# A change to a kernel

A Trainium2 kernel in Tile. Each change is traced through the code before it is run; then its result is given, and at the end why.

## The inputs

From the reference program:

~~~python
D_MODEL = 1024
BATCH = 1
SEQ = 1024
DEPTH = 1
CHUNK = 64
D_CONV_A = D_MODEL
KERNEL_A = 31
D_INNER = 2 * D_MODEL
HEAD_DIM_SSM = 64
N_HEADS_SSM = D_INNER // HEAD_DIM_SSM
N_GROUPS = 4
D_STATE = 128
KERNEL_SSM = 4
D_XBC = D_INNER + 2 * N_GROUPS * D_STATE
D_IN_PROJ = 2 * D_CONV_A + D_INNER + D_XBC + N_HEADS_SSM
D_FF = 2816
KERNEL_FFN = 3
N_BRANCH = 2
N_MOD = 6
EPS = 1e-6
EPS_SSM_NORM = 1e-5
kernel_name = "hybrid_conformer_ssd_convffn_block"
_first_inputs = setup_inputs
_narrow_inputs = setup_inputs
~~~

The reference program's inputs, by name, type and shape:

~~~text
x: float32 [1, 1024, 1024]
c: float32 [1, 1024]
w_ada: float32 [1, 1024, 6144]
b_ada: float32 [1, 6144]
norm1_g: float32 [1, 1024]
w_in: float32 [1, 1024, 7200]
conv_a_w: float32 [1, 31, 1024]
conv_a_b: float32 [1, 1024]
ln_a_g: float32 [1, 1024]
ln_a_b: float32 [1, 1024]
w_a_out: float32 [1, 1024, 1024]
b_a_out: float32 [1, 1024]
conv_ssm_w: float32 [1, 4, 3072]
conv_ssm_b: float32 [1, 3072]
dt_bias: float32 [1, 32]
a_log: float32 [1, 32]
d_skip: float32 [1, 32]
ssm_norm_g: float32 [1, 2048]
w_b_out: float32 [1, 2048, 1024]
w_gate: float32 [1, 1024, 2048]
b_gate: float32 [1, 2048]
w_o: float32 [1, 1024, 1024]
norm2_g: float32 [1, 1024]
w_up: float32 [1, 1024, 5632]
conv_ffn_w: float32 [1, 3, 5632]
conv_ffn_b: float32 [1, 5632]
w_down: float32 [1, 2816, 1024]
norm_f_g: float32 [1024]
~~~

## The kernel

This version passes the check below.

~~~python
from contextlib import ExitStack
import concourse.bass as bass
import concourse.tile as tile
from concourse import mybir
from concourse._compat import with_exitstack
F32 = mybir.dt.float32
F32R = mybir.dt.float32r
AF = mybir.ActivationFunctionType
ALU = mybir.AluOpType
AX = mybir.AxisListType
PSUM = bass.MemoryType.PSUM
DRAM = bass.MemoryType.DRAM
P = 128
D = 1024
T = 1024
HT = 512
KD = D // P
NMOD = 6
DI = 2048
NH = 32
NG = 4
HG = NH // NG
HD = 64
CL = 128
NC = T // CL
DFF = 2816
NF = DFF // P
KA = 31
KS = 4
KF = 3
EPS = 1e-6
EPS_SSM = 1e-5
_COLS = [
    ("c", KD), ("b_ada", NMOD * KD), ("norm1_g", KD),
    ("conv_a_w", KD * KA), ("conv_a_b", KD), ("ln_a_g", KD), ("ln_a_b", KD), ("b_a_out", KD),
    ("conv_ssm_w", 24 * KS), ("conv_ssm_b", 24), ("d_skip", 16), ("ssm_norm_g", 16),
    ("b_gate", 16), ("norm2_g", KD), ("conv_ffn_w", 2 * NF * KF), ("conv_ffn_b", 2 * NF),
    ("norm_f_g", KD),
]
_OFF = {}
_n = 0
for _name, _w in _COLS:
    _OFF[_name] = (_n, _w)
    _n += _w
NPAR = _n
@with_exitstack
def block_kernel(ctx: ExitStack, tc: tile.TileContext, xT, par, cst, i2, dtp, w_ada, w_in, w_dt,
                 w_gate, w_a_out, w_b_out, w_o, w_up, w_down, out):
    nc = tc.nc
    V, S, G, PE = nc.vector, nc.scalar, nc.gpsimd, nc.tensor
    cpool = ctx.enter_context(tc.tile_pool(name="cpool", bufs=1))
    hpool = ctx.enter_context(tc.tile_pool(name="hpool", bufs=16))
    wpool = ctx.enter_context(tc.tile_pool(name="wpool", bufs=3))
    xpool = ctx.enter_context(tc.tile_pool(name="xpool", bufs=8))
    tpool = ctx.enter_context(tc.tile_pool(name="tpool", bufs=2))
    dram = ctx.enter_context(tc.tile_pool(name="dram", bufs=1, space=DRAM))
    psd = ctx.enter_context(tc.tile_pool(name="psd", bufs=2, space=PSUM))
    pss = ctx.enter_context(tc.tile_pool(name="pss", bufs=4, space=PSUM))
    def dense_ps(name):
        return psd.tile([P, T], F32, tag="d", name=name)
    def small_ps(name):
        return pss.tile([P, HT], F32, tag="s", name=name)
    def big_tmp(name):
        return tpool.tile([P, T], F32, tag="big", name=name)
    def bc_tile(name):
        return tpool.tile([P, T], F32, tag="bc", name=name, bufs=3)
    def mul(o, a, b):
        V.tensor_tensor(o, a, b, ALU.mult)
    def add(o, a, b):
        V.tensor_tensor(o, a, b, ALU.add)
    def stt(o, a, s, b, op0, op1):
        V.scalar_tensor_tensor(o, a, s, b, op0, op1)
    pars = cpool.tile([P, NPAR], F32, name="pars")
    csts = cpool.tile([P, 3 * P], F32, name="csts")
    i2s = cpool.tile([2 * NH, NH], F32, name="i2s")
    i2r = cpool.tile([2 * NH, NH], F32R, name="i2r")
    dtps = cpool.tile([P, 2, NH], F32, name="dtps")
    half = cpool.tile([P, 8], F32, name="half")
    nc.sync.dma_start(pars, par)
    nc.sync.dma_start(csts, cst)
    nc.sync.dma_start(i2s, i2)
    nc.sync.dma_start(dtps, dtp)
    G.memset(half, -0.5)
    ident, tri, ones = csts[:, 0:P], csts[:, P:2 * P], csts[:, 2 * P:3 * P]
    V.tensor_copy(i2r, i2s)
    def col(name, i=0, n=1):
        o = _OFF[name][0]
        return pars[:, o + i:o + i + n]
    hi_of = {}
    class Weights:
        def __init__(self):
            self.todo = []
            self.ready = []
        def plan(self, ap, tag):
            self.todo.append((ap, tag))
        def fetch(self):
            if not self.todo:
                return
            ap, tag = self.todo.pop(0)
            raw = wpool.tile([P, 1024], F32, tag="raw", name=f"raw_{tag}", bufs=2)
            nc.sync.dma_start(raw, ap)
            whi = wpool.tile([P, 1024], F32R, tag="whi", name=f"whi_{tag}")
            wlo = wpool.tile([P, 1024], F32R, tag="wlo", name=f"wlo_{tag}")
            S.copy(whi, raw)
            V.tensor_tensor(wlo, raw, whi.bitcast(F32), ALU.subtract)
            self.ready.append((tag, whi, wlo))
        def next(self, tag):
            while len(self.ready) < 3 and self.todo:
                self.fetch()
            got, whi, wlo = self.ready.pop(0)
            assert got == tag, (got, tag)
            self.fetch()
            return whi, wlo
    W = Weights()
    for j in (0,):
        W.plan(w_dt, "dt")
    xbc_tile = lambda g: [32 + 4 * g + j for j in range(4)] + [48 + g, 52 + g]
    for g in range(NG):
        if g == 0:
            for m in xbc_tile(0):
                W.plan(w_in[m], f"in{m}")
        if g + 1 < NG:
            for m in xbc_tile(g + 1):
                W.plan(w_in[m], f"in{m}")
        for j in range(4):
            W.plan(w_in[16 + 4 * g + j], f"in{16 + 4 * g + j}")
    for i in range(KD):
        W.plan(w_in[8 + i], f"in{8 + i}")
        W.plan(w_in[i], f"in{i}")
        W.plan(w_gate[2 * i], f"ga{2 * i}")
        W.plan(w_gate[2 * i + 1], f"ga{2 * i + 1}")
    for hk in range(2):
        for m in range(KD):
            W.plan(w_b_out[hk, m], f"bo{hk}_{m}")
    for m in range(KD):
        W.plan(w_a_out[m], f"ao{m}")
    for th in range(2):
        for m in range(KD):
            W.plan(w_o[m], f"o{th}_{m}")
    groups = [(4 * i, min(4, NF - 4 * i)) for i in range((NF + 3) // 4)]
    after = {}
    for gi, (k0, n) in enumerate(groups):
        after.setdefault(min(k0 + n, NF - 1), []).append(gi)
    boff = 0
    dblocks = {}
    for gi, (k0, n) in enumerate(groups):
        nb = n * D // 1024
        dblocks[gi] = list(range(boff, boff + nb))
        boff += nb
    for i in range(NF):
        W.plan(w_up[i], f"up{i}")
        W.plan(w_up[NF + i], f"up{NF + i}")
        for gi in after.get(i, []):
            for b in dblocks[gi]:
                W.plan(w_down[b], f"dn{b}")
    def dense(ps, w, xs, halves=(0, 1), w0=0, stride=P, first=True, last=True, joint=True):
        whi, wlo = w
        nk = len(xs)
        orders = [halves] if joint else [(h,) for h in halves]
        for hs in orders:
            for k in range(nk):
                a, b = xs[k]
                lh = whi[:, w0 + k * stride:w0 + k * stride + P]
                ll = wlo[:, w0 + k * stride:w0 + k * stride + P]
                for h in hs:
                    sl = slice(h * HT, (h + 1) * HT)
                    PE.matmul(ps[:, sl], lh, a[:, sl], start=first and k == 0, stop=False)
                    PE.matmul(ps[:, sl], lh, b[:, sl], start=False, stop=False)
                for h in hs:
                    sl = slice(h * HT, (h + 1) * HT)
                    PE.matmul(ps[:, sl], ll, a[:, sl], start=False, stop=last and k == nk - 1)
    def split(src, name):
        hi = hpool.tile([P, T], F32R, tag="h", name=f"{name}_hi")
        lo = hpool.tile([P, T], F32R, tag="h", name=f"{name}_lo")
        S.copy(hi, src)
        V.tensor_tensor(lo, src, hi.bitcast(F32), ALU.subtract)
        return hi, lo
    small = ctx.enter_context(tc.tile_pool(name="small", bufs=2))
    def rstd_row(sqs, h, scale, eps, name):
        sl = slice(h * HT, (h + 1) * HT)
        ps = small_ps(f"{name}_sum{h}")
        for i, q in enumerate(sqs):
            PE.matmul(ps, ones, q[:, sl], start=i == 0, stop=i == len(sqs) - 1)
        junk = small.tile([P, 4, P], F32, tag="junk", name=f"{name}_junk{h}", bufs=1)
        idb = ident.unsqueeze(1).broadcast_to([P, 4, P])
        mul(junk, ps.rearrange("p (a b) -> p a b", a=4), idb)
        ms = small.tile([P, 4], F32, tag="ms", name=f"{name}_ms{h}")
        V.tensor_reduce(ms, junk, AX.X, ALU.add)
        V.tensor_scalar(ms, ms, scale, eps, ALU.mult, ALU.add)
        rs = small.tile([P, 4], F32, tag="rs", name=f"{name}_rs{h}")
        G.tensor_tensor(rs, ms, half[:, 0:4], ALU.pow)
        dg = small.tile([P, 4, P], F32, tag="junk", name=f"{name}_dg{h}", bufs=1)
        mul(dg, idb, rs.unsqueeze(2).broadcast_to([P, 4, P]))
        ps2 = small_ps(f"{name}_row{h}")
        PE.matmul(ps2, ones, dg.rearrange("p a b -> p (a b)"), start=True, stop=True)
        return ps2
    mod = cpool.tile([P, NMOD * KD], F32, name="mod")
    sc = cpool.tile([P, KD], F32, name="sc")
    th = cpool.tile([P, KD], F32, name="th")
    S.activation(th, col("c", 0, KD), AF.Tanh, scale=0.5)
    stt(sc, th, 1.0, col("c", 0, KD), ALU.add, ALU.mult)
    V.tensor_scalar(sc, sc, 0.5, None, ALU.mult)
    def halve(name, i, n):
        V.tensor_scalar(col(name, i, n), col(name, i, n), 0.5, None, ALU.mult)
    halve("conv_ssm_w", 0, 24 * KS)
    halve("conv_ssm_b", 0, 24)
    halve("conv_a_w", 0, KD * KA)
    halve("ln_a_g", 0, KD)
    halve("ln_a_b", 0, KD)
    halve("b_gate", 0, 16)
    halve("conv_ffn_w", 0, NF * KF)
    halve("conv_ffn_b", 0, NF)
    def ada(q, engines=None):
        acc = big_tmp(f"ada_acc{q}")
        for k in range(KD):
            raw = wpool.tile([P, 1024], F32, tag="raw", name=f"ada_{q}_{k}", bufs=2)
            nc.sync.dma_start(raw, w_ada[k, :, q * D:(q + 1) * D])
            if k == 0:
                V.tensor_scalar(acc, raw, sc[:, 0:1], None, ALU.mult)
            else:
                stt(acc, raw, sc[:, k:k + 1], acc, ALU.mult, ALU.add)
        for hh in range(2):
            ps = small_ps(f"ada_ps{q}_{hh}")
            for j in range(4):
                PE.transpose(ps[:, j * P:(j + 1) * P], acc[:, (4 * hh + j) * P:(4 * hh + j + 1) * P], ident)
            m = mod[:, q * KD + 4 * hh:q * KD + 4 * hh + 4]
            V.tensor_reduce(m, ps.rearrange("p (a b) -> p a b", a=4), AX.X, ALU.add)
            add(m, m, col("b_ada", q * KD + 4 * hh, 4))
    xs_in = []
    for k in range(KD):
        t = xpool.tile([P, T], F32, tag="x", name=f"xin{k}")
        nc.sync.dma_start(t, xT[k])
        xs_in.append(t)
    ada(1)
    ada(0)
    sqs = []
    for k in range(KD):
        q = bc_tile(f"xsq{k}")
        S.activation(q, xs_in[k], AF.Square)
        sqs.append(q)
    n1 = [small_ps(f"n1_sum{h}") for h in range(2)]
    rows = []
    for k in range(KD):
        for h in range(2):
            PE.matmul(n1[h], ones, sqs[k][:, h * HT:(h + 1) * HT], start=k == 0, stop=k == KD - 1)
    def rstd_from(ps, scale, eps, name):
        junk = small.tile([P, 4, P], F32, tag="junk", name=f"{name}_junk", bufs=1)
        idb = ident.unsqueeze(1).broadcast_to([P, 4, P])
        mul(junk, ps.rearrange("p (a b) -> p a b", a=4), idb)
        ms = small.tile([P, 4], F32, tag="ms", name=f"{name}_ms")
        V.tensor_reduce(ms, junk, AX.X, ALU.add)
        V.tensor_scalar(ms, ms, scale, eps, ALU.mult, ALU.add)
        rs = small.tile([P, 4], F32, tag="rs", name=f"{name}_rs")
        G.tensor_tensor(rs, ms, half[:, 0:4], ALU.pow)
        dg = small.tile([P, 4, P], F32, tag="junk", name=f"{name}_dg", bufs=1)
        mul(dg, idb, rs.unsqueeze(2).broadcast_to([P, 4, P]))
        ps2 = small_ps(f"{name}_row")
        PE.matmul(ps2, ones, dg.rearrange("p a b -> p (a b)"), start=True, stop=True)
        return ps2
    rows = [rstd_from(n1[h], 1.0 / D, EPS, f"n1_{h}") for h in range(2)]
    for k in range(KD):
        for h in range(2):
            sl = slice(h * HT, (h + 1) * HT)
            mul(xs_in[k][:, sl], xs_in[k][:, sl], rows[h])
    A1 = cpool.tile([P, KD], F32, name="A1")
    stt(A1, mod[:, KD:2 * KD], 1.0, col("norm1_g", 0, KD), ALU.add, ALU.mult)
    hs = []
    for k in range(KD):
        hi = hpool.tile([P, T], F32R, tag="h", name=f"h_hi{k}")
        lo = hpool.tile([P, T], F32R, tag="h", name=f"h_lo{k}")
        S.activation(hi, xs_in[k], AF.Identity, scale=A1[:, k:k + 1], bias=mod[:, k:k + 1])
        V.tensor_scalar(xs_in[k], xs_in[k], A1[:, k:k + 1], mod[:, k:k + 1], ALU.mult, ALU.add)
        V.tensor_tensor(lo, xs_in[k], hi.bitcast(F32), ALU.subtract)
        hs.append((hi, lo))
    yd = dram.tile([16, P, T], F32, name="yd")
    gd = dram.tile([16, P, T], F32, name="gd")
    with ExitStack() as sctx:
        sp = sctx.enter_context(tc.tile_pool(name="sp", bufs=2))
        s1 = sctx.enter_context(tc.tile_pool(name="s1", bufs=1))
        ps = dense_ps("dt_ps")
        dense(ps, W.next("dt"), hs)
        dtT = bc_tile("dtT")[0:NH]
        S.copy(dtT, ps[0:NH, :])
        psx = small_ps("dt_tok")
        for c in range(NC):
            PE.transpose(psx[:, c * NH:(c + 1) * NH], dtT[:, c * CL:(c + 1) * CL], ident[0:NH, 0:NH])
        dt = s1.tile([P, NC, NH], F32, name="dt")
        ea = s1.tile([P, NH], F32, name="ea")
        S.activation(ea, dtps[:, 1], AF.Exp)
        tmps = bc_tile("dt_tmp").rearrange("p (n c h) -> p n c h", n=4, c=NC)
        ev, zv, wv, qv = (tmps[:, n] for n in range(4))
        xv = bc_tile("dt_x")[:, 0:NC * NH].rearrange("p (c h) -> p c h", c=NC)
        add(xv, psx[:, 0:NC * NH].rearrange("p (c h) -> p c h", c=NC),
            dtps[:, 0].unsqueeze(1).broadcast_to([P, NC, NH]))
        stt(ev, xv, -1.0, xv, ALU.mult, ALU.max)
        S.activation(ev, ev, AF.Exp, scale=-1.0)
        V.tensor_scalar(zv, ev, 2.0, None, ALU.add)
        V.reciprocal(wv, zv)
        mul(zv, ev, wv)
        mul(wv, zv, zv)
        V.tensor_scalar(qv, wv, 1.0 / 15, None, ALU.mult)
        for n in (13, 11, 9, 7, 5, 3):
            stt(qv, qv, 1.0 / n, wv, ALU.add, ALU.mult)
        stt(qv, qv, 1.0, zv, ALU.add, ALU.mult)
        V.tensor_scalar(xv, xv, 0.0, None, ALU.max)
        stt(dt, qv, 2.0, xv, ALU.mult, ALU.add)
        da = ev
        stt(da, dt, -1.0, ea.unsqueeze(1).broadcast_to([P, NC, NH]), ALU.mult, ALU.mult)
        psa = small_ps("acum_ps")
        daf = da.rearrange("p c h -> p (c h)")
        PE.matmul(psa[:, 0:256], tri, daf, start=True, stop=True)
        PE.matmul(psa[:, 256:512], ones, daf, start=True, stop=True)
        acum = s1.tile([P, NC, NH], F32, name="acum")
        S.copy(acum, psa[:, 0:256].rearrange("p (c h) -> p c h", c=NC))
        cd = s1.tile([P, NC, NH], F32, name="cd")
        S.activation(cd, psa[:, 256:512].rearrange("p (c h) -> p c h", c=NC), AF.Exp)
        dte = s1.tile([P, NC, NH], F32, name="dte")
        V.tensor_tensor(dte, psa[:, 256:512].rearrange("p (c h) -> p c h", c=NC), acum, ALU.subtract)
        S.activation(dte, dte, AF.Exp)
        AH = s1.tile([2 * NH, T], F32R, name="AH")
        for hf in range(2):
            sl = slice(hf * HT, (hf + 1) * HT)
            pst = small_ps(f"acT{hf}")
            for c in range(4):
                PE.transpose(pst[0:NH, c * CL:(c + 1) * CL], acum[:, 4 * hf + c, :], ident)
            S.copy(AH[0:NH, sl], pst[0:NH, :])
            V.tensor_tensor(AH[NH:2 * NH, sl], pst[0:NH, :], AH[0:NH, sl].bitcast(F32), ALU.subtract)
        def xbc(m, dst):
            t = m - 32
            ps = dense_ps(f"xbc_ps{t}")
            dense(ps, W.next(f"in{m}"), hs)
            wc = lambda i: col("conv_ssm_w", t * KS + i)
            S.activation(dst, ps, AF.Identity, scale=wc(KS - 1), bias=col("conv_ssm_b", t))
            for j in range(1, KS):
                stt(dst[:, j:], ps[:, :T - j], wc(KS - 1 - j), dst[:, j:], ALU.mult, ALU.add)
            tt = big_tmp(f"xbc_t{t}")
            S.activation(tt, dst, AF.Tanh)
            stt(dst, tt, 1.0, dst, ALU.add, ALU.mult)
        def xbc_group(g):
            xs = [xpool.tile([P, T], F32, tag="x", name=f"xs{g}_{j}") for j in range(4)]
            b, c = bc_tile(f"B{g}"), bc_tile(f"C{g}")
            for m, dst in zip(xbc_tile(g), xs + [b, c]):
                xbc(m, dst)
            return b, c, xs
        def ssd(g, b, c, xs):
            prev = [sp.tile([P, 4, 512], F32, tag="prev", name=f"prev{g}_{hf}") for hf in range(2)]
            hsl = slice(HG * g, HG * g + HG)
            for hf in range(2):
                xdt = sp.tile([P, 4, 512], F32, tag="xdt", name=f"xdt{g}_{hf}", bufs=1)
                btok = sp.tile([P, 4, P], F32, tag="btok", name=f"btok{g}_{hf}", bufs=1)
                cbm = sp.tile([P, 4, P], F32, tag="cbm", name=f"cbm{g}_{hf}", bufs=1)
                psb = small_ps(f"btok_ps{g}_{hf}")
                for i in range(4):
                    cc = 4 * hf + i
                    PE.transpose(psb[:, i * P:(i + 1) * P], b[:, cc * CL:(cc + 1) * CL], ident)
                S.copy(btok, psb.rearrange("p (a b) -> p a b", a=4))
                for i in range(4):
                    cc = 4 * hf + i
                    pst = small_ps(f"xtok_ps{g}_{cc}")
                    for j in range(4):
                        PE.transpose(pst[:, j * P:(j + 1) * P], xs[j][:, cc * CL:(cc + 1) * CL], ident)
                    mul(xdt[:, i].rearrange("p (h d) -> p h d", h=HG), pst.rearrange("p (h d) -> p h d", h=HG),
                        dt[:, cc, hsl].unsqueeze(2).broadcast_to([P, HG, HD]))
                    if cc == NC - 1:
                        continue
                    xdd = sp.tile([P, 512], F32, tag="xdd", name=f"xdd{g}_{cc}")
                    mul(xdd.rearrange("p (h d) -> p h d", h=HG), xdt[:, i].rearrange("p (h d) -> p h d", h=HG),
                        dte[:, cc, hsl].unsqueeze(2).broadcast_to([P, HG, HD]))
                    pss_ = small_ps(f"st_ps{g}_{cc}")
                    PE.matmul(pss_, btok[:, i], xdd, start=True, stop=True)
                    nxt = prev[(cc + 1) // 4][:, (cc + 1) % 4]
                    if cc == 0:
                        S.copy(nxt, pss_)
                    else:
                        mul(xdd.rearrange("p (h d) -> p h d", h=HG),
                            prev[hf][:, i].rearrange("p (h d) -> p h d", h=HG),
                            cd[:, cc, hsl].unsqueeze(2).broadcast_to([P, HG, HD]))
                        add(nxt, xdd, pss_)
                psc = small_ps(f"cb_ps{g}_{hf}")
                for i in range(4):
                    cc = 4 * hf + i
                    sl = slice(cc * CL, (cc + 1) * CL)
                    PE.matmul(psc[:, i * P:(i + 1) * P], b[:, sl], c[:, sl], start=True, stop=True)
                mul(cbm, psc.rearrange("p (a b) -> p a b", a=4), tri.unsqueeze(1).broadcast_to([P, 4, P]))
                tsl = slice(hf * HT, (hf + 1) * HT)
                for j in range(4):
                    E = sp.tile([P, 512], F32, tag="E", name=f"E{g}_{hf}_{j}")
                    psy = small_ps(f"yd_ps{g}_{hf}_{j}")
                    for e in range(2):
                        h = HG * g + 2 * j + e
                        psn = small_ps(f"ac_ps{hf}_{h}")
                        PE.matmul(psn, i2r[:, h:h + 1].broadcast_to([2 * NH, P]), AH[:, tsl], start=True, stop=True)
                        S.activation(E[e * HD:(e + 1) * HD], psn[e * HD:(e + 1) * HD], AF.Exp)
                        dec = sp.tile([P, 4, P], F32, tag="dec", name=f"dec{hf}_{h}")
                        for i in range(4):
                            V.tensor_scalar(dec[:, i], psn[:, i * P:(i + 1) * P], acum[:, 4 * hf + i, h:h + 1], 0.0,
                                            ALU.subtract, ALU.min)
                        S.activation(dec, dec, AF.Exp)
                        mul(dec, dec, cbm)
                        for i in range(4):
                            PE.matmul(psy[e * HD:(e + 1) * HD, i * CL:(i + 1) * CL],
                                      xdt[:, i, (2 * j + e) * HD:(2 * j + e + 1) * HD], dec[:, i],
                                      start=True, stop=True)
                    yt = xs[j]
                    stt(yt[:, tsl], yt[:, tsl], col("d_skip", 4 * g + j), psy, ALU.mult, ALU.add)
                    i0 = 1 if hf == 0 else 0
                    pso = small_ps(f"yo_ps{g}_{hf}_{j}")
                    for i in range(i0, 4):
                        cc = 4 * hf + i
                        PE.matmul(pso[:, i * CL:(i + 1) * CL], prev[hf][:, i, j * P:(j + 1) * P],
                                  c[:, cc * CL:(cc + 1) * CL], start=True, stop=True)
                    mul(E[:, i0 * CL:], E[:, i0 * CL:], pso[:, i0 * CL:])
                    ysl = slice(hf * HT + i0 * CL, (hf + 1) * HT)
                    add(yt[:, ysl], yt[:, ysl], E[:, i0 * CL:])
        def zgate(g, xs):
            sqsum = None
            for j in range(4):
                m = 16 + 4 * g + j
                ps = dense_ps(f"z_ps{m}")
                dense(ps, W.next(f"in{m}"), hs)
                tt = big_tmp(f"z_t{m}")
                S.activation(tt, ps, AF.Tanh, scale=0.5)
                stt(tt, tt, 1.0, ps, ALU.add, ALU.mult)
                mul(xs[j], xs[j], tt)
                if sqsum is None:
                    sqsum = sp.tile([P, T], F32, tag="ysq", name=f"ysq{g}", bufs=1)
                    S.activation(sqsum, xs[j], AF.Square)
                else:
                    q = big_tmp(f"ysq{g}_{j}")
                    S.activation(q, xs[j], AF.Square)
                    G.tensor_tensor(sqsum, sqsum, q, ALU.add)
            rows = [rstd_row([sqsum], h, 1.0 / 512, 4.0 * EPS_SSM, f"yn{g}") for h in range(2)]
            for j in range(4):
                for h in range(2):
                    sl = slice(h * HT, (h + 1) * HT)
                    stt(xs[j][:, sl], xs[j][:, sl], col("ssm_norm_g", 4 * g + j), rows[h], ALU.mult, ALU.mult)
                nc.sync.dma_start(yd[4 * g + j], xs[j])
        cur = xbc_group(0)
        for g in range(NG):
            ssd(g, *cur)
            nxt = xbc_group(g + 1) if g + 1 < NG else None
            zgate(g, cur[2])
            cur = nxt
            ada_q = (2, 4, 3, 5)[g]
            ada(ada_q)
    cus = []
    for i in range(KD):
        psg = dense_ps(f"ag_ps{i}")
        dense(psg, W.next(f"in{8 + i}"), hs)
        tt = big_tmp(f"ag_t{i}")
        S.activation(tt, psg, AF.Tanh, scale=0.5)
        psv = dense_ps(f"av_ps{i}")
        dense(psv, W.next(f"in{i}"), hs)
        u = bc_tile(f"u{i}")
        stt(u, tt, 1.0, psv, ALU.add, ALU.mult)
        cu = xpool.tile([P, T], F32, tag="x", name=f"cu{i}")
        wc = lambda n: col("conv_a_w", i * KA + n)
        S.activation(cu, u, AF.Identity, scale=wc(KA - 1), bias=col("conv_a_b", i))
        for j in range(1, KA):
            stt(cu[:, j:], u[:, :T - j], wc(KA - 1 - j), cu[:, j:], ALU.mult, ALU.add)
        cus.append(cu)
        for m in (2 * i, 2 * i + 1):
            ps = dense_ps(f"g_ps{m}")
            dense(ps, W.next(f"ga{m}"), hs)
            tt = big_tmp(f"g_t{m}")
            S.activation(tt, ps, AF.Tanh, scale=0.5, bias=col("b_gate", m))
            nc.sync.dma_start(gd[m], tt)
    with ExitStack() as mctx:
        mp = mctx.enter_context(tc.tile_pool(name="mp", bufs=2))
        accs = [None] * KD
        for hk in range(2):
            ys = []
            for k in range(KD):
                raw = bc_tile(f"y_in{hk}_{k}")
                nc.sync.dma_start(raw, yd[8 * hk + k])
                ys.append(split(raw, f"y{hk}_{k}"))
            for m in range(KD):
                ps = dense_ps(f"bo_ps{hk}_{m}")
                dense(ps, W.next(f"bo{hk}_{m}"), ys)
                if hk == 0:
                    accs[m] = mp.tile([P, T], F32, tag="acc", name=f"acc{m}", bufs=8)
                    S.copy(accs[m], ps)
                else:
                    gt = big_tmp(f"gb{m}")
                    nc.sync.dma_start(gt, gd[8 + m])
                    add(accs[m], accs[m], ps)
                    stt(accs[m], gt, 1.0, accs[m], ALU.add, ALU.mult)
        sums = [small_ps(f"ln_sum{h}") for h in range(2)]
        for k in range(KD):
            for h in range(2):
                PE.matmul(sums[h], ones, cus[k][:, h * HT:(h + 1) * HT], start=k == 0, stop=k == KD - 1)
        mean = mp.tile([P, T], F32, tag="mean", name="mean", bufs=1)
        for h in range(2):
            S.activation(mean[:, h * HT:(h + 1) * HT], sums[h], AF.Copy, scale=1.0 / D)
        sqsum = mp.tile([P, T], F32, tag="lnsq", name="ln_sq", bufs=1)
        for k in range(KD):
            V.tensor_tensor(cus[k], cus[k], mean, ALU.subtract)
            if k == 0:
                S.activation(sqsum, cus[k], AF.Square)
            else:
                q = big_tmp(f"ln_sq{k}")
                S.activation(q, cus[k], AF.Square)
                G.tensor_tensor(sqsum, sqsum, q, ALU.add)
        rows = [rstd_row([sqsum], h, 1.0 / D, EPS, "ln") for h in range(2)]
        us = []
        for k in range(KD):
            for h in range(2):
                sl = slice(h * HT, (h + 1) * HT)
                stt(cus[k][:, sl], cus[k][:, sl], col("ln_a_g", k), rows[h], ALU.mult, ALU.mult)
            tt = big_tmp(f"ln_t{k}")
            S.activation(tt, cus[k], AF.Tanh, bias=col("ln_a_b", k))
            V.tensor_scalar(cus[k], cus[k], col("ln_a_b", k), None, ALU.add)
            stt(cus[k], tt, 1.0, cus[k], ALU.add, ALU.mult)
            us.append(split(cus[k], f"u{k}"))
        for m in range(KD):
            ps = dense_ps(f"ao_ps{m}")
            dense(ps, W.next(f"ao{m}"), us)
            gt = big_tmp(f"gta{m}")
            nc.sync.dma_start(gt, gd[m])
            sv = bc_tile(f"sa{m}")
            S.activation(sv, ps, AF.Identity, bias=col("b_a_out", m))
            stt(sv, gt, 1.0, sv, ALU.add, ALU.mult)
            add(accs[m], accs[m], sv)
        ms = [split(accs[m], f"mix{m}") for m in range(KD)]
        gt1 = cpool.tile([P, KD], F32, name="gt1")
        V.tensor_scalar(gt1, mod[:, 2 * KD:3 * KD], 0.5, None, ALU.mult)
        x2 = []
        for k in range(KD):
            t = xpool.tile([P, T], F32, tag="x", name=f"x2_{k}")
            nc.sync.dma_start(t, xT[k])
            x2.append(t)
        A2 = cpool.tile([P, KD], F32, name="A2")
        stt(A2, mod[:, 4 * KD:5 * KD], 1.0, col("norm2_g", 0, KD), ALU.add, ALU.mult)
        h2 = [None] * KD
        rows = []
        for th_ in range(2):
            sl = slice(th_ * HT, (th_ + 1) * HT)
            sqsum = mp.tile([P, HT], F32, tag="n2sq", name=f"n2_sq{th_}")
            for m in range(KD):
                ps = dense_ps(f"o_ps{th_}_{m}")
                dense(ps, W.next(f"o{th_}_{m}"), ms, halves=(th_,))
                stt(x2[m][:, sl], ps[:, sl], gt1[:, m:m + 1], x2[m][:, sl], ALU.mult, ALU.add)
                if m == 0:
                    S.activation(sqsum, x2[m][:, sl], AF.Square)
                else:
                    q = mp.tile([P, HT], F32, tag="n2q", name=f"n2_q{th_}_{m}")
                    S.activation(q, x2[m][:, sl], AF.Square)
                    G.tensor_tensor(sqsum, sqsum, q, ALU.add)
            psq = small_ps(f"n2_sum{th_}")
            PE.matmul(psq, ones, sqsum, start=True, stop=True)
            rows.append(rstd_from(psq, 1.0 / D, EPS, f"n2_{th_}"))
        for k in range(KD):
            hi = hpool.tile([P, T], F32R, tag="h", name=f"h2_hi{k}")
            lo = hpool.tile([P, T], F32R, tag="h", name=f"h2_lo{k}")
            h2[k] = (hi, lo)
        for th_ in range(2):
            sl = slice(th_ * HT, (th_ + 1) * HT)
            for k in range(KD):
                hi, lo = h2[k]
                f = mp.tile([P, HT], F32, tag="n2f", name=f"n2_f{th_}_{k}")
                mul(f, x2[k][:, sl], rows[th_])
                sa, sb = A2[:, k:k + 1], mod[:, 3 * KD + k:3 * KD + k + 1]
                S.activation(hi[:, sl], f, AF.Identity, scale=sa, bias=sb)
                V.tensor_scalar(f, f, sa, sb, ALU.mult, ALU.add)
                V.tensor_tensor(lo[:, sl], f, hi[:, sl].bitcast(F32), ALU.subtract)
    gt2 = mod[:, 5 * KD:6 * KD]
    with ExitStack() as fctx:
        fp = fctx.enter_context(tc.tile_pool(name="fp", bufs=2))
        def up(m):
            ps = dense_ps(f"up_ps{m}")
            dense(ps, W.next(f"up{m}"), h2)
            dst = bc_tile(f"up{m}")
            wc = lambda i: col("conv_ffn_w", m * KF + i)
            S.activation(dst, ps, AF.Identity, scale=wc(KF - 1), bias=col("conv_ffn_b", m))
            for j in range(1, KF):
                stt(dst[:, j:], ps[:, :T - j], wc(KF - 1 - j), dst[:, j:], ALU.mult, ALU.add)
            return dst
        acts = {}
        for i in range(NF):
            fg = up(i)
            tt = big_tmp(f"up_t{i}")
            S.activation(tt, fg, AF.Tanh)
            stt(fg, tt, 1.0, fg, ALU.add, ALU.mult)
            fv = up(NF + i)
            mul(fg, fg, fv)
            hi = fp.tile([P, T], F32R, tag="act", name=f"act_hi{i}", bufs=12)
            lo = fp.tile([P, T], F32R, tag="act", name=f"act_lo{i}", bufs=12)
            S.copy(hi, fg)
            V.tensor_tensor(lo, fg, hi.bitcast(F32), ALU.subtract)
            acts[i] = (hi, lo)
            for gi in after.get(i, []):
                k0, n = groups[gi]
                per = 1024 // (n * P)
                for bi, blk in enumerate(dblocks[gi]):
                    w = W.next(f"dn{blk}")
                    for mm in range(per):
                        m = bi * per + mm
                        ps = dense_ps(f"dn_ps{gi}_{m}")
                        dense(ps, w, [acts[k0 + k] for k in range(n)], w0=mm * P, stride=per * P)
                        stt(x2[m], ps, gt2[:, m:m + 1], x2[m], ALU.mult, ALU.add)
        sqsum = fp.tile([P, T], F32, tag="fsq", name="f_sq", bufs=1)
        for m in range(KD):
            if m == 0:
                S.activation(sqsum, x2[m], AF.Square)
            else:
                q = big_tmp(f"f_q{m}")
                S.activation(q, x2[m], AF.Square)
                add(sqsum, sqsum, q)
        for h in range(2):
            row = rstd_row([sqsum], h, 1.0 / D, EPS, "nf")
            sl = slice(h * HT, (h + 1) * HT)
            for m in range(KD):
                stt(x2[m][:, sl], x2[m][:, sl], col("norm_f_g", m), row, ALU.mult, ALU.mult)
                nc.sync.dma_start(out[m][:, sl], x2[m][:, sl])
def _pack(v, np):
    return np.ascontiguousarray(np.asarray(v, np.float32).reshape(-1, P).T)
def _pack_conv(w, np):
    k, ch = w.shape
    return np.ascontiguousarray(w.reshape(k, ch // P, P).transpose(2, 1, 0).reshape(P, -1))
def _blocks(w, np):
    k, n = w.shape
    return w.reshape(k // P, P, n // P, P).transpose(2, 1, 0, 3).reshape(n // P, P, k)
def _layout(np, x, c, w_ada, b_ada, norm1_g, w_in, conv_a_w, conv_a_b, ln_a_g, ln_a_b, w_a_out, b_a_out,
            conv_ssm_w, conv_ssm_b, dt_bias, a_log, d_skip, ssm_norm_g, w_b_out, w_gate, b_gate, w_o,
            norm2_g, w_up, conv_ffn_w, conv_ffn_b, w_down, norm_f_g):
    f = {
        "c": _pack(c, np), "b_ada": _pack(b_ada, np), "norm1_g": _pack(norm1_g, np),
        "conv_a_w": _pack_conv(conv_a_w[0], np), "conv_a_b": _pack(conv_a_b, np), "ln_a_g": _pack(ln_a_g, np),
        "ln_a_b": _pack(ln_a_b, np), "b_a_out": _pack(b_a_out, np),
        "conv_ssm_w": _pack_conv(conv_ssm_w[0], np), "conv_ssm_b": _pack(conv_ssm_b, np),
        "d_skip": _pack(np.repeat(d_skip[0], HD), np), "ssm_norm_g": _pack(ssm_norm_g, np),
        "b_gate": _pack(b_gate, np), "norm2_g": _pack(norm2_g, np),
        "conv_ffn_w": _pack_conv(conv_ffn_w[0], np), "conv_ffn_b": _pack(conv_ffn_b, np),
        "norm_f_g": _pack(norm_f_g, np),
    }
    par = np.concatenate([f[n] for n, _ in _COLS], axis=1)
    eye = np.eye(P, dtype=np.float32)
    cst = np.concatenate([eye, np.triu(np.ones((P, P), np.float32)), np.ones((P, P), np.float32)], axis=1)
    i2 = np.concatenate([np.eye(NH, dtype=np.float32)] * 2, axis=0)
    dtp = np.broadcast_to(np.stack([dt_bias[0], a_log[0]]), (P, 2, NH))
    nin = w_in.shape[-1] - NH
    wdt = np.zeros((D, P), np.float32)
    wdt[:, :NH] = w_in[0][:, nin:]
    bo = np.stack([_blocks(w_b_out[0][h * 1024:(h + 1) * 1024], np) for h in range(2)])
    dn = []
    for i in range((NF + 3) // 4):
        n = min(4, NF - 4 * i)
        per = 1024 // (n * P)
        w = w_down[0][4 * i * P:(4 * i + n) * P]
        w = w.reshape(n, P, D // (per * P), per * P).transpose(2, 1, 0, 3).reshape(-1, P, 1024)
        dn.append(w)
    arrays = [
        x[0].T.reshape(KD, P, T), par, cst, i2, dtp, w_ada[0].reshape(KD, P, NMOD * D),
        _blocks(w_in[0][:, :nin], np), _blocks(wdt, np)[0], _blocks(w_gate[0], np), _blocks(w_a_out[0], np),
        bo, _blocks(w_o[0], np), _blocks(w_up[0], np), np.concatenate(dn, axis=0),
    ]
    return [np.ascontiguousarray(a) for a in arrays]
_NAMES = ["xT", "par", "cst", "i2", "dtp", "w_ada", "w_in", "w_dt", "w_gate", "w_a_out", "w_b_out", "w_o",
          "w_up", "w_down"]
def kernel(**inputs):
    import numpy as np
    import concourse.bacc as bacc
    from concourse.bass_utils import run_bass_kernel_spmd
    nc = bacc.Bacc("TRN2", target_bir_lowering=False, num_devices=1)
    laid = _layout(np, **{k: np.asarray(v) for k, v in inputs.items()})
    arrays, args = {}, []
    for name, a in zip(_NAMES, laid):
        arrays[f"in_{name}"] = a
        args.append(nc.dram_tensor(f"in_{name}", a.shape, mybir.dt.from_np(a.dtype), kind="ExternalInput").ap())
    args.append(nc.dram_tensor("out_0", (KD, P, T), F32, kind="ExternalOutput").ap())
    with tile.TileContext(nc) as tc:
        block_kernel(tc, *args)
    r = run_bass_kernel_spmd(nc, [arrays], core_ids=[0])
    return np.ascontiguousarray(r.results[0]["out_0"].reshape(D, T).T).reshape(1, T, D)
~~~

## The check

Each version is built for the chip and then run in the instruction-level simulator with its race detector on. The run must end, and the outputs must be finite and agree with the reference within bounds. A version can fail by a data race, a semaphore race, a deadlock, NaN or inf, wrong values, a read of memory that it has not written, or a refusal by the build. The simulator fills memory that was never written with NaN and refuses most reads of bytes that still belong to an earlier tile. Tile gives a tile its slot at its first write; tiles of one tag take their slots in the order in which the code first writes them, while other ready work may be reordered; a deadlock over slots is found when the kernel is built. The race detector takes semaphore waits and drains, with what follows from them, as order. Queue order serves between TensorE's matmuls and transposes, except in the row-tile case below; on another engine it does not order a compute instruction's write after an earlier compute instruction's read, whatever the distance. It also counts as data races, when nothing orders them, two engines on one PSUM bank and 32-partition quadrant, reads included; two matmuls from different row tiles of one tiling mode into one bank and quadrant; and two Pool instructions in which different Q7 cores both read or both write the same 16 partitions, the cores being counted from each operand's start partition. A wait on an engine's compute instruction covers its earlier compute instructions. Most reads of SBUF or PSUM bytes last written under another tensor's name are refused, padding included.

## Change 1, to the kernel above

~~~diff
--- before.py
+++ after.py
@@ -72,16 +72,19 @@
         V.scalar_tensor_tensor(o, a, s, b, op0, op1)
     pars = cpool.tile([P, NPAR], F32, name="pars")
     csts = cpool.tile([P, 3 * P], F32, name="csts")
-    i2s = cpool.tile([2 * NH, NH], F32, name="i2s")
+    cst2 = bc_tile("cst2")
+    i2s = cst2[0:2 * NH, 3 * P:3 * P + NH]
     i2r = cpool.tile([2 * NH, NH], F32R, name="i2r")
     dtps = cpool.tile([P, 2, NH], F32, name="dtps")
     half = cpool.tile([P, 8], F32, name="half")
     nc.sync.dma_start(pars, par)
-    nc.sync.dma_start(csts, cst)
+    nc.sync.dma_start(csts, cst[:, 0:3 * P])
+    nc.sync.dma_start(cst2[:, 0:3 * P], cst[:, 3 * P:6 * P])
     nc.sync.dma_start(i2s, i2)
     nc.sync.dma_start(dtps, dtp)
     G.memset(half, -0.5)
-    ident, tri, ones = csts[:, 0:P], csts[:, P:2 * P], csts[:, 2 * P:3 * P]
+    ident, tri, ones = (csts[:, i * P:(i + 1) * P] for i in range(3))
+    cums, lower, upper = (cst2[:, i * P:(i + 1) * P] for i in range(3))
     V.tensor_copy(i2r, i2s)
     def col(name, i=0, n=1):
         o = _OFF[name][0]
@@ -306,16 +309,21 @@
         stt(dt, qv, 2.0, xv, ALU.mult, ALU.add)
         da = ev
         stt(da, dt, -1.0, ea.unsqueeze(1).broadcast_to([P, NC, NH]), ALU.mult, ALU.mult)
-        psa = small_ps("acum_ps")
         daf = da.rearrange("p c h -> p (c h)")
-        PE.matmul(psa[:, 0:256], tri, daf, start=True, stop=True)
-        PE.matmul(psa[:, 256:512], ones, daf, start=True, stop=True)
+        psa, psb = small_ps("acum_ps"), small_ps("tot_ps")
+        PE.matmul(psa[:, 0:256], cums, daf, start=True, stop=True)
+        PE.matmul(psa[:, 256:512], lower, daf, start=True, stop=True)
+        PE.matmul(psb[:, 0:256], upper, daf, start=True, stop=True)
+        PE.matmul(psb[:, 256:512], ones, daf, start=True, stop=True)
+        ch = lambda q, i: q[:, 256 * i:256 * i + 256].rearrange("p (c h) -> p c h", c=NC)
         acum = s1.tile([P, NC, NH], F32, name="acum")
-        S.copy(acum, psa[:, 0:256].rearrange("p (c h) -> p c h", c=NC))
+        S.copy(acum, ch(psa, 0))
+        mid = s1.tile([P, NC, NH], F32, name="mid")
+        S.copy(mid, ch(psa, 1))
         cd = s1.tile([P, NC, NH], F32, name="cd")
-        S.activation(cd, psa[:, 256:512].rearrange("p (c h) -> p c h", c=NC), AF.Exp)
+        S.activation(cd, ch(psb, 1), AF.Exp)
         dte = s1.tile([P, NC, NH], F32, name="dte")
-        V.tensor_tensor(dte, psa[:, 256:512].rearrange("p (c h) -> p c h", c=NC), acum, ALU.subtract)
+        V.tensor_tensor(dte, ch(psb, 0), acum, ALU.subtract)
         S.activation(dte, dte, AF.Exp)
         AH = s1.tile([2 * NH, T], F32R, name="AH")
         for hf in range(2):
@@ -363,7 +371,7 @@
                         dt[:, cc, hsl].unsqueeze(2).broadcast_to([P, HG, HD]))
                     if cc == NC - 1:
                         continue
-                    xdd = sp.tile([P, 512], F32, tag="xdd", name=f"xdd{g}_{cc}")
+                    xdd = sp.tile([P, 512], F32, tag="e5", name=f"xdd{g}_{cc}", bufs=5)
                     mul(xdd.rearrange("p (h d) -> p h d", h=HG), xdt[:, i].rearrange("p (h d) -> p h d", h=HG),
                         dte[:, cc, hsl].unsqueeze(2).broadcast_to([P, HG, HD]))
                     pss_ = small_ps(f"st_ps{g}_{cc}")
@@ -384,14 +392,17 @@
                 mul(cbm, psc.rearrange("p (a b) -> p a b", a=4), tri.unsqueeze(1).broadcast_to([P, 4, P]))
                 tsl = slice(hf * HT, (hf + 1) * HT)
                 for j in range(4):
-                    E = sp.tile([P, 512], F32, tag="E", name=f"E{g}_{hf}_{j}")
+                    E = sp.tile([P, 512], F32, tag="e5", name=f"E{g}_{hf}_{j}", bufs=5)
                     psy = small_ps(f"yd_ps{g}_{hf}_{j}")
                     for e in range(2):
                         h = HG * g + 2 * j + e
                         psn = small_ps(f"ac_ps{hf}_{h}")
                         PE.matmul(psn, i2r[:, h:h + 1].broadcast_to([2 * NH, P]), AH[:, tsl], start=True, stop=True)
-                        S.activation(E[e * HD:(e + 1) * HD], psn[e * HD:(e + 1) * HD], AF.Exp)
-                        dec = sp.tile([P, 4, P], F32, tag="dec", name=f"dec{hf}_{h}")
+                        ep = slice(e * HD, (e + 1) * HD)
+                        for i in range(4):
+                            S.activation(E[ep, i * CL:(i + 1) * CL], psn[ep, i * CL:(i + 1) * CL], AF.Exp,
+                                         bias=mid[ep, 4 * hf + i, h:h + 1])
+                        dec = sp.tile([P, 4, P], F32, tag="e5", name=f"dec{hf}_{h}", bufs=5)
                         for i in range(4):
                             V.tensor_scalar(dec[:, i], psn[:, i * P:(i + 1) * P], acum[:, 4 * hf + i, h:h + 1], 0.0,
                                             ALU.subtract, ALU.min)
@@ -635,7 +646,10 @@
     }
     par = np.concatenate([f[n] for n, _ in _COLS], axis=1)
     eye = np.eye(P, dtype=np.float32)
-    cst = np.concatenate([eye, np.triu(np.ones((P, P), np.float32)), np.ones((P, P), np.float32)], axis=1)
+    one = np.ones((P, P), np.float32)
+    lower = one * (np.arange(P)[:, None] < CL // 2)
+    tri = np.triu(one)
+    cst = np.concatenate([eye, tri, one, tri - lower, lower, one - lower], axis=1).astype(np.float32)
     i2 = np.concatenate([np.eye(NH, dtype=np.float32)] * 2, axis=0)
     dtp = np.broadcast_to(np.stack([dt_bias[0], a_log[0]]), (P, 2, NH))
     nin = w_in.shape[-1] - NH
~~~

### Trace

**Step 1. Hunks in order.**
- Setup: `i2s` loses its own tile and becomes columns 384:416 of `cst2`, a `bc_tile` (tag `bc`, 3 slots of [128, 1024] F32). A second DMA loads `cst` columns 384:768 into `cst2[:, 0:384]`. `cums, lower, upper` are views of `cst2`.
- dt section: two PSUM tiles `psa`, `psb` (tag `s`, 4 slots), four matmuls, a new SBUF tile `mid` [128, 8, 32]. `acum`, `cd`, `dte` read other columns.
- `xdd`: tag becomes `e5`, 5 slots.
- `E` and `dec`: tag `e5`. The single Exp becomes four, each with a bias from `mid`.
- Host: `cst` grows from 384 to 768 columns.

**Step 2. Does the host data match the slices?**
The concatenation is `[eye, tri, one, tri - lower, lower, one - lower]`, 6 × 128 = 768 columns. `csts` takes 0:384: identity, triangle, ones. `cst2[:, 0:384]` takes 384:768: `cums` = tri − lower, `lower`, `upper` = one − lower. The final `.astype(np.float32)` keeps the dtype. `lower[p, m]` is 1 where p < 64, since `np.arange(P)[:, None]` runs along rows, the partition and contraction axis. Data and views agree.

**Step 3. Is the algebra kept?**
A matmul computes `lhsT.T @ rhs`, as the Trainium skill's TensorE page states. Write A_m for the inclusive prefix sum of `da` in one chunk, M = A_63 and L = A_127.
- `cums`: sum over p ≤ m minus sum over p < 64, so `acum` = A_m − M. At m = 0 this is A_0 − M, at m = 63 it is 0, and at m = 127 it is L − M.
- `lower`: M on every output partition.
- `upper`: L − M on every partition; `ones`: L.

`cd` = exp(`ch(psb, 1)`) = exp(L), as before. `dte` = `ch(psb, 0)` − `acum` = (L − M) − (A_m − M) = L − A_m, as before. `dec` uses psn − acum, in which M cancels for t and s of one chunk, and column block i pairs with `acum[:, 4 * hf + i, h:h + 1]`, the same chunk. `E` needs exp(A_t). Now `psn` holds A_t − M, and `bias=mid[ep, 4 * hf + i, h:h + 1]` adds M.

Chunk checks: hf = 0, i = 0 uses chunk 0; hf = 0, i = 3 uses chunk 3; hf = 1, i = 3 uses chunk 7. `AH[:, tsl]` columns i·128 onward hold that same chunk. The ScalarE page gives `func(scale * in + bias)` with a per-partition bias, so the formula holds. All remaining uses of `acum` (the `AH` transposes, `dec`, `dte`) have been visited; none needs the absolute value. Magnitudes in `acum` only shrink or change sign, and `dec` is still clamped by `ALU.min` with 0.0.

**Step 4. Can `cst2` starve or deadlock tag `bc`?**
`cst2` is first written by the setup DMAs and last read by the `upper` matmul, far later. In between come `xsq0`…`xsq7`, `dtT`, `dt_x`, `dt_tmp`. Slots come from a free pool at the first write, so two remain: call `cst2`'s slot 0.
- `xsq0` takes 1, `xsq1` takes 2. `xsq2` waits for the two n1 matmuls on `xsq0`. Those write `n1[0]` and `n1[1]`, and need no later `bc` tile. `xsq7` follows likewise.
- `dtT` takes one slot. `dt_x` is written by `add(xv, psx…)`, taking the other. `dt_tmp` is first written by `stt(ev, …)`, after the transposes have read `dtT`, so it takes `dtT`'s slot.
- `daf` lives in `dt_tmp`; the four matmuls need `cst2` and `dt_tmp`, both resident. Then `cst2` is freed, before `B0`, `C0`.

In code order a free slot exists at every first write, and tiles of a tag are first written in that order. Hence the earliest unexecuted instruction can always proceed, and no cycle forms.

**Step 5. Are the bytes of `cst2` written under its own name before each read?**
`V.tensor_copy(i2r, i2s)` reads [0:64, 384:416], written by the `i2` DMA of shape [64, 32]. The matmuls read 0:384 on 128 partitions, written by the second `cst` DMA. Columns 416:1024 are never read. `cst2` still owns its slot, so no `xsq` tile can overwrite it. The dependencies DMA to V and DMA to PE are on tiles Tile tracks. Nothing unwritten is touched.

**Step 6. PSUM tiles in the dt section.**
Tag `s` has 4 slots; live here are `psa` and `psb`, `psx` having been read by `add(xv, …)`. The two `pst` tiles follow. Each matmul writes 256 fp32 columns, half a bank. The second `start=True` clears the bank's bits but not its data, as the PSUM page says, and neither group accumulates further, so both halves stand. `psb` is read by S (`cd`) and by V (`dte`), a pair that would collide in one bank if concurrent; Tile serializes same-bank accesses of two engines within a tensor. The V instruction has one PSUM input, `ch(psb, 0)`, and one SBUF input. S may read PSUM. `mid` is filled by `S.copy(mid, ch(psa, 1))` in full, [128, 8, 32].

**Step 7. Does `e5` with five slots deadlock?**
Six slots across three tags become five in one. First-write order for one hf: `xdd` for each chunk but the last (cc = 7 is skipped), then per j: `E_j`, `dec` for e = 0, `dec` for e = 1.
- hf = 0: `xdd0` is written, read by the st matmul and released. `xdd1` is rewritten for the `cd` product and released by `add(nxt, …)`.
- j = 0: `E_0`, dec, dec hold three. j = 1: `E_1` and a dec make five.
- Last j = 3 of hf = 1: same pattern, and the next group's `xdd` follows.

Sequential execution needs at most three at once, so the argument of step 4 applies to `e5` and `s` together.

**Step 8. Shapes, coverage and legality in `e5`.**
All three are 2048 bytes per partition. `E[ep, i*CL…]` over i = 0..3 and e = 0, 1 writes all 128 × 512 before `mul(E[:, i0 * CL:], …)`. `dec` is wholly written by four tensor_scalar instructions; `xdd` by one `mul`. So slot reuse leaves no foreign bytes to read. Bias and input start at partition 0 or 64 alike, and bias is fp32 [64, 1]. `psn` is now read by four S and four V instructions in one bank, serialized as in step 6.

**Step 9. Names and space.**
`psb` inside `ssd` is local there; `mid`, `ch`, `lower` are not rebound later in `block_kernel`. Space: +1024 bytes for `mid`, −2048 for the slot, less `i2s`: a net fall.

**Step 10. Weighing.**
No fault survives. The riskiest new access is the late `PE.matmul(psb[:, 0:256], upper, daf, …)` on a rotating `bc` slot held over eight `xsq` tiles; the two free slots, with `PE.matmul(n1[h], ones, sqs[k]…)` releasing each square in turn, close it. A strictly rotating slot choice would be the way to be wrong, but slots come from a free pool. The forecast is a pass.

Verdict before the run: it passes the check (chance of passing: 85 in 100).

### Result

The version passed the check.

## Why change 1 passed

A near version was refused by the build:

~~~text
ValueError: Not enough space for pool "s1" with 9.125 kb per partition, max_allocated=0 in MemoryType.SB. There was 7.09375 kb per partition left
  Pool allocated at kernel.py:279
  line 683, in kernel: block_kernel(tc, *args)
~~~

From that version to this one:

~~~diff
--- before.py
+++ after.py
@@ -72,15 +72,18 @@
         V.scalar_tensor_tensor(o, a, s, b, op0, op1)
     pars = cpool.tile([P, NPAR], F32, name="pars")
-    csts = cpool.tile([P, 6 * P], F32, name="csts")
-    i2s = cpool.tile([2 * NH, NH], F32, name="i2s")
+    csts = cpool.tile([P, 3 * P], F32, name="csts")
+    cst2 = bc_tile("cst2")
+    i2s = cst2[0:2 * NH, 3 * P:3 * P + NH]
     i2r = cpool.tile([2 * NH, NH], F32R, name="i2r")
     dtps = cpool.tile([P, 2, NH], F32, name="dtps")
     half = cpool.tile([P, 8], F32, name="half")
     nc.sync.dma_start(pars, par)
-    nc.sync.dma_start(csts, cst)
+    nc.sync.dma_start(csts, cst[:, 0:3 * P])
+    nc.sync.dma_start(cst2[:, 0:3 * P], cst[:, 3 * P:6 * P])
     nc.sync.dma_start(i2s, i2)
     nc.sync.dma_start(dtps, dtp)
     G.memset(half, -0.5)
-    ident, tri, ones, cums, lower, upper = (csts[:, i * P:(i + 1) * P] for i in range(6))
+    ident, tri, ones = (csts[:, i * P:(i + 1) * P] for i in range(3))
+    cums, lower, upper = (cst2[:, i * P:(i + 1) * P] for i in range(3))
     V.tensor_copy(i2r, i2s)
     def col(name, i=0, n=1):
@@ -369,5 +372,5 @@
                     if cc == NC - 1:
                         continue
-                    xdd = sp.tile([P, 512], F32, tag="xdd", name=f"xdd{g}_{cc}")
+                    xdd = sp.tile([P, 512], F32, tag="e5", name=f"xdd{g}_{cc}", bufs=5)
                     mul(xdd.rearrange("p (h d) -> p h d", h=HG), xdt[:, i].rearrange("p (h d) -> p h d", h=HG),
                         dte[:, cc, hsl].unsqueeze(2).broadcast_to([P, HG, HD]))
@@ -390,5 +393,5 @@
                 tsl = slice(hf * HT, (hf + 1) * HT)
                 for j in range(4):
-                    E = sp.tile([P, 512], F32, tag="E", name=f"E{g}_{hf}_{j}")
+                    E = sp.tile([P, 512], F32, tag="e5", name=f"E{g}_{hf}_{j}", bufs=5)
                     psy = small_ps(f"yd_ps{g}_{hf}_{j}")
                     for e in range(2):
@@ -400,5 +403,5 @@
                             S.activation(E[ep, i * CL:(i + 1) * CL], psn[ep, i * CL:(i + 1) * CL], AF.Exp,
                                          bias=mid[ep, 4 * hf + i, h:h + 1])
-                        dec = sp.tile([P, 4, P], F32, tag="dec", name=f"dec{hf}_{h}")
+                        dec = sp.tile([P, 4, P], F32, tag="e5", name=f"dec{hf}_{h}", bufs=5)
                         for i in range(4):
                             V.tensor_scalar(dec[:, i], psn[:, i * P:(i + 1) * P], acum[:, 4 * hf + i, h:h + 1], 0.0,
~~~

The change could most easily have broken on SBUF space. The near version's build message says pool `s1` needs 9.125 kb per partition and 7.09375 was left, 2080 bytes too few. The 9.125 recounts as `dt`, `acum`, `cd`, `dte` and `mid` at 1024 bytes each, `ea` at 128 and `AH` at 4096. The deciding rule, that a pool must fit in what remains, comes from the message.

Two edits make room. `csts` returns to `3 * P` columns and the other constants and `i2s` move into `cst2 = bc_tile("cst2")`, an existing `bc` slot: 1536 + 128 = 1664 bytes saved. `tag="e5"` with `bufs=5` replaces three tags of two 2048-byte slots: 2048 saved. By this sum neither alone covers 2080; together 3712 leave 1632 spare (not run separately).

The sharing must not starve anything. `cst2` holds one of three `bc` slots until the `upper` matmul. The squares use the other two, each released by its `n1` matmuls; then `dtT` and `dt_x` take them, and `dt_tmp` gets `dtT`'s slot after the transposes. Tag `e5` has five slots, and code order needs at most three. The algebra holds because `bias=mid[ep, 4 * hf + i, h:h + 1]` restores the half-chunk sum that `tri - lower` removes.

On a chip. No chip run of this version is shown, and a pass in the simulator leaves that open.

The trace in hindsight. The forecast was right. Step 9 decided the space question: "+1024 bytes for `mid`, −2048 for the slot, less `i2s`" recounts to a net fall of 1152 bytes. Step 7 closed the sharing of `e5`, and step 4 that of `bc`, though partly on a false ground. Step 10 ranked `cst2`'s slot as the main risk, whereas the near version failed on space.

Step 3 is false in "Magnitudes in `acum` only shrink or change sign": at m = 0 the value goes from A_0 to A_0 − M, whose magnitude grows whenever |M| exceeds 2|A_0|. The outcome does not rest on it, since the offset cancels in `dec` and `dte` and is restored in `E`.

Step 4 is false in "In code order a free slot exists at every first write" and in the line drawn from it, that the earliest unexecuted instruction can always proceed. The code writes all eight squares before the first `n1` matmul, so at `xsq2` the three slots hold `cst2`, `xsq0` and `xsq1`. No deadlock follows, because the matmuls on `xsq0` are ready, need no later `bc` tile and may run ahead of the waiting square, as the step's own line on `xsq2` says.

Step 1 is false in "`acum`, `cd`, `dte` read other columns" for two of the three: `acum` still reads columns 0:256 of `psa`, and `cd` still reads columns 256:512, now of `psb`. Nothing later rests on it.

The pass settles, for the checker, the doubts about slot deadlock on `bc` and `e5`, and the algebra.

To carry over. When a change adds constants or tiles to a nearly full SBUF and pays by sharing slots, add up the bytes saved against the bytes added. Then walk each shared tag's first writes and last reads to see that a slot always comes free.
